# A change to a kernel

A Trainium2 kernel in Tile. Each change is traced through the code before it is run; then its result is given, and at the end why.

## The inputs

From the reference program:

~~~python
D_MODEL = 1024
BATCH = 1
SEQ = 256
DEPTH = 2
N_MIXERS = 4
RMS_EPS = 1e-6
LN_EPS = 1e-5
NEG_INF = -1e30
BIG = 1e9
D_FF = -(-8 * D_MODEL // (3 * 256)) * 256
CONV_WIDTH = 31
NSA_HEAD_DIM = 64
NSA_HEADS = D_MODEL // NSA_HEAD_DIM
NSA_KV_GROUPS = 4
NSA_CMP_BLOCK = 32
NSA_CMP_STRIDE = 16
NSA_SLC_BLOCK = 64
NSA_TOP_N = 16
NSA_LOCAL_BLOCKS = 2
NSA_WINDOW = 512
NSA_Q_CHUNK = 32
NSA_PROJ = NSA_HEADS * NSA_HEAD_DIM + 6 * NSA_KV_GROUPS * NSA_HEAD_DIM + 3 * NSA_HEADS
ROPE_THETA = 500000.0
ROPE_DIMS = NSA_HEAD_DIM // 4
S5_GROUP = 16
S5_STATE = 64
S5_N_GROUPS = D_MODEL // S5_GROUP
POOL_WINDOWS = (2, 4, 8, 16)
POOL_GROUP = D_MODEL // len(POOL_WINDOWS)
N_A_LAYERS = DEPTH // 2
N_B_LAYERS = DEPTH - N_A_LAYERS
N_META = 16
EPS = 1e-6
NEG_INF_2 = -1e30
D_FF_2 = 2816
GLA_HEADS = 4
GLA_DK = D_MODEL // 2 // GLA_HEADS
GLA_DV = D_MODEL // GLA_HEADS
GLA_QK = GLA_HEADS * GLA_DK
GLA_V = GLA_HEADS * GLA_DV
GLA_RANK = 16
GLA_TAU = 16.0
CHUNK = 64
N_Q_HEADS = 16
def setup_inputs(seed=0):
    out = dict(first_inputs(seed))
    for name, value in second_inputs(seed + 1).items():
        if name != "x":
            out[name + "_2"] = value
    return out
def setup_inputs(seed=0):
    import zlib
    import numpy as np
    out = dict(_drawn_inputs(seed))
    spreads = {}
    factors = {'nsa_q_gain': 8.0,
     'nsa_k_gain': 8.0,
     'nsa_cmp_pos': 6.304,
     'nsa_cmp_b1': 5.514,
     'gla_norm_2': 14.813,
     'kv_norm_2': 14.544,
     'swa_sinks_2': 48.154}
    for name, (base, spread) in spreads.items():
        noise = np.random.default_rng([zlib.crc32(name.encode()), seed]).standard_normal(out[name].shape)
        drawn = base * np.exp(spread * noise) if base else spread * noise
        out[name] = __import__('jax').numpy.asarray(drawn.astype(out[name].dtype))
    for name, factor in factors.items():
        out[name] = (out[name] * factor).astype(out[name].dtype)
    return out
~~~

## The kernel

This version passes the check below. Parts that the changes do not touch are left out, as marked.

~~~python
import math
from contextlib import ExitStack, contextmanager, nullcontext
import numpy as np
import concourse.bacc as _bacc
import concourse.bass as bass
import concourse.tile as tile
from concourse import mybir
F32 = mybir.dt.float32
F32R = mybir.dt.float32r
BF16 = mybir.dt.bfloat16
I32 = mybir.dt.int32
AF = mybir.ActivationFunctionType
ALU = mybir.AluOpType
AX = mybir.AxisListType
PSUM = bass.MemoryType.PSUM
P = 128
D = 1024
KD = D // P
SEQ = 256
NM = 16
L2 = SEQ + NM
FF = 2816
MF = FF // P
UW = 2048
CW = 31
EPS = 1e-6
LN_EPS = 1e-5
NEG = -1e30
def fm_units(w, order=None):
    k, m = w.shape
    t = w.reshape(k // P, P, m // P, P)
    if order is not None:
        t = t[:, :, order]
    t = t.transpose(2, 0, 1, 3).reshape(-1, UW // P, P, P)
    return np.ascontiguousarray(t.transpose(0, 2, 1, 3).reshape(-1, P, UW))
def tm_units(w):
    k, m = w.shape
    t = w.reshape(k // 512, 4, P, m // 512, 512).transpose(3, 0, 2, 1, 4)
    return np.ascontiguousarray(t.reshape(-1, P, UW))
def out_units(w):
    w = w.reshape(2, 2, 4, 64, D).transpose(0, 2, 1, 3, 4).reshape(2, 512, D)
    return [fm_units(x) for x in w]
def pairs(n):
    return [i // 2 + (i % 2) * (n // 2) for i in range(n)]
def cols(v):
    v = np.asarray(v)
    return np.moveaxis(v.reshape(v.shape[:-1] + (v.shape[-1] // P, P)), -1, 0)
# ... lines 48 to 105 left out
def shape_consts():
# ... lines 107 to 135 left out
    o["rep"] = np.tile(np.eye(16, dtype=f), (1, 8))
    o["trig"] = np.ascontiguousarray(np.broadcast_to(tab, (P, 16)))
    return o
TAPS = {
    0: (("dve", 0, 16), ("pool", 16, 31)),
    1: (("dve", 0, 31),),
    2: (("pool", 0, 31),),
    3: (("dve", 0, 31),),
    4: (("dve", 0, 31),),
    5: (("pool", 0, 23), ("dve", 23, 31)),
    6: (("pe", 0, 31),),
    7: (("pe", 0, 12), ("dve", 12, 24), ("pool", 24, 31)),
}
BANKS = dict.fromkeys("abcd", 2)
COMMON = ("fg", "fs", "fu", "sq", "sqacc", "rv", "ry", "rq", "r", "rr", "rtok", "pv", "tl")
class Pre:
    def __init__(self, b, src, gi, T, cols=None):
        self.b, self.src, self.gi, self.T, self.cols = b, src, gi, T, cols
        self.hi, self.lo, self.acc, self.k = [], [], None, 0
    def feed(self):
        b, k, T = self.b, self.k, self.T
        nc = b.nc
        s = self.src[k]
        hi = b.t(b.gp, [P, L2], F32R, "ghi")[:, :T]
        lo = b.t(b.gp, [P, L2], F32R, "glo")[:, :T]
        g = b.gains[:, self.gi, k:k + 1]
        i = nc.scalar.activation(hi, s, AF.Copy, scale=g)
        self.last = i, nc.vector.scalar_tensor_tensor(lo, s, g, hi.bitcast(F32), op0=ALU.mult, op1=ALU.subtract)
        self.hi.append(hi)
        self.lo.append(lo)
        sq = b.small("sq", bufs=3)[:, :T]
        nc.scalar.activation(sq, s, AF.Square)
# ... lines 168 to 172 left out
            self.r = b.rsqrt(self.acc, T, b.eps)
        else:
            self.r = b.small("rtok", 4)[:, :len(self.cols)]
            b.pow_rsqrt(self.r, self.acc, len(self.cols), 1.0)
    def all(self):
        for _ in range(KD):
            self.feed()
        return self
class LazyJobs:
    def __init__(self, makers):
        self.makers, self.made = makers, {}
    def __len__(self):
        return len(self.makers)
    def __getitem__(self, i):
        if i not in self.made:
            self.made[i] = self.makers[i]()
        return self.made[i]
NSA_PLAN = (28, 10, 10, 12, 12, 12, 12, 16, 8, 12, 12, 4, 0, 0, 0, 0, 2, 4, 0, 9, 0, 9, 2, 0, 0, 2, 4, 4, 2)
NSA_EVENTS = (("w0", 2), ("w1", 2), ("kv2", 4), ("kv0", 7), ("c0", 9), ("c1", 9), ("c", 11), ("q1", 10), ("p01", 12),
              ("p00", 12), ("f01", 14), ("d01", 15), ("f00", 15), ("d00", 17), ("p11", 14), ("p10", 17), ("f11", 21),
              ("f10", 23), ("d11", 27), ("d10", 28))
SWA_PLAN = (24, 6, 8, 10, 0, 0, 0, 0, 0, 0, 10, 2, 8, 8, 12)
SWA_EVENTS = (("q1", 4), ("m11", 5), ("m10", 5), ("f01", 7), ("d01", 8), ("f00", 8), ("d00", 10), ("f11", 13), ("d11", 16),
              ("f10", 15), ("d10", 16))
GLA_PLAN = (25, 4, 12, 12, 12)
NBG = 4
SLAG = 3
NLAG = 3
BGA = 2
BGD = 4
BGPOOL = False
NP = 1
NDUM = 20
NWARM = 28
class B:
    def __init__(self, tc, nc, a, ctx):
        self.tc, self.nc, self.a = tc, nc, a
        pool = lambda **k: ctx.enter_context(tc.tile_pool(**k))
        self.cp = pool(name="const", bufs=1)
        self.wp = pool(name="w", bufs=3)
        self.hp = pool(name="h", bufs=1)
        self.gp = pool(name="g", bufs=KD)
        self.sp = pool(name="small", bufs=1)
        self.pp = pool(name="ps", bufs=1, space=PSUM)
        self.nu = 0
        self.cur = None
        self.n = 0
        self.fence = None
        self.pin = False
        self.ahead, self.slow = [], False
    def name(self, s):
        self.n += 1
        return f"{s}_{self.n}"
    def t(self, pool, shape, dt=F32, tag=None, **k):
        return pool.tile(shape, dt, tag=tag, name=self.name(tag), **k)
    def small(self, tag, n=L2, dt=F32, **k):
        return self.t(self.sp if tag in COMMON else self.ph, [P, n], dt, tag, **k)
    def big(self, *shape, tag="big", dt=F32, parts=P):
        return self.t(self.bp, [P] + list(shape), dt, tag, bufs=self.nbig[tag])[:parts]
    @contextmanager
    def phase(self, name, psum, **nbig):
        with ExitStack() as ctx:
            pool = lambda **k: ctx.enter_context(self.tc.tile_pool(reuse_waits="tile", **k))
            self.nps, self.nbig = psum, nbig
            self.nth = {}
            self.bp = pool(name=name + "_big", bufs=1)
            self.ph = pool(name=name + "_ph", bufs=2)
            yield
    def ps(self, use="pm"):
        n = self.nth.get(use, 0)
        self.nth[use] = n + 1
        groups = self.nps[use]
        tag = groups[n % len(groups)]
        return self.t(self.pp, [P, 512], F32, "ps" + tag, bufs=BANKS[tag])
    def after(self, i):
        return nullcontext() if i is None else self.tc.issue_after(i.ins)
    def pe(self, fn, *a, **k):
        with self.after(self.pe_last if self.pin else None):
            i = fn(*a, **k)
        if self.pin:
            self.pe_last = i
        return i
    def mm(self, *a, **k):
        return self.pe(self.nc.tensor.matmul, *a, **k)
    @contextmanager
    def pinned(self):
        self.pin, self.pe_last = True, None
        yield
        self.pin = self.slow = False
    def consts(self):
        nc = self.nc
        c = self.cp
        self.h = []
        self.gains = self.t(c, [P, 17, KD], tag="gains")
        nc.scalar.dma_start(self.gains, self.a["gains"])
        for i, q in enumerate((nc.sync, nc.scalar)):
            h = self.t(self.hp, [P, 4, L2], tag=f"h{i}")
            q.dma_start(h, self.a["hT"][:, i])
            self.h += [h[:, k] for k in range(4)]
        self.eps = self.t(c, [P, 1], tag="eps")
        nc.gpsimd.memset(self.eps, EPS)
        self.table(self.eps)
        self.idle = self.t(c, [P, 2 * P], BF16, "idle")
        nc.gpsimd.memset(self.idle, 0.0)
        self.keep_clock(NWARM)
        self.convc = self.small("convc", 36 * KD, bufs=1)
        self.ident = self.t(c, [P, P], tag="ident")
        self.mean = self.t(c, [P, P], tag="mean")
        nc.gpsimd.memset(self.mean, 1.0 / D)
        self.lneps = self.t(c, [P, 1], tag="lneps")
        nc.gpsimd.memset(self.lneps, LN_EPS)
        self.mcol = self.t(c, [P, 1], tag="mcol")
        nc.gpsimd.memset(self.mcol, 1.0 / D)
        self.mhalf = self.t(c, [P, 16], tag="mhalf")
        nc.gpsimd.memset(self.mhalf, -0.5)
# ... lines 288 to 304 left out
        nc.gpsimd.tensor_copy(self.identb, self.ident)
        self.attmask = self.t(c, [P, 272], I32, "attmask")
        nc.sync.dma_start(self.attmask, self.a["attmask"])
        self.meandv = self.t(c, [P, P], tag="meandv")
        nc.gpsimd.memset(self.meandv, 1.0 / 256)
        self.reset = self.t(c, [P, L2], tag="reset")
        nc.gpsimd.memset(self.reset, 1.0)
        for i in (0, 16, 80, 144, 208):
            nc.gpsimd.memset(self.reset[:, i:i + 1], 0.0)
    def fetch(self, cols=UW, src=None):
        nc = self.nc
        order = ()
        if self.fence is not None:
            self.fence[0] -= 1
            if self.fence[0] < 0:
                order = self.fence[1]
                self.fence = None
        raw = self.t(self.wp, [P, cols], F32, "raw")
        hi = self.t(self.wp, [P, cols], F32R, "whi")
        lo = self.t(self.wp, [P, cols], F32R, "wlo")
        if src is None:
            src = self.a["wall"][self.nu]
            self.nu += 1
        nc.sync.dma_start(raw, src)
        eng = nc.gpsimd if self.slow and BGPOOL else nc.vector
        def piece(i, n, wide):
            def f(*after):
                with ExitStack() as ctx:
                    for x in after + tuple(order):
                        ctx.enter_context(self.after(x))
                    q = slice(i * n, (i + 1) * n)
                    if wide:
                        nc.scalar.activation(hi[:, q], raw[:, q], AF.Copy)
                    else:
                        eng.tensor_sub(lo[:, q], raw[:, q], hi[:, q].bitcast(F32))
            return f
        work = []
        if self.slow:
            na = cols // BGA
            nd = cols // BGD
            for i in range(BGA):
                work += [piece(i, na, True)] + [piece(j, nd, False) for j in range(i * BGD // BGA, (i + 1) * BGD // BGA)]
        else:
            for i in range(2):
                work += [piece(i, cols // 2, True), piece(2 * i, cols // 4, False), piece(2 * i + 1, cols // 4, False)]
        return hi, lo, work
    def unit(self, *what):
        u = self.ahead.pop(0) if self.ahead else self.fetch(*what)
        while u[2]:
            u[2].pop(0)()
        if self.pin:
            while len(self.ahead) < 2:
                self.ahead.append(self.fetch())
                if not self.slow:
                    self.background(6)
        return u[:2]
    def background(self, n, *after):
        for u in self.ahead:
            while u[2] and n:
                u[2].pop(0)(*after)
                n -= 1
    def raw(self, pieces):
        raw = self.t(self.wp, [P, UW], F32, "raw")
        w = UW // pieces
        for i in range(pieces):
            self.nc.sync.dma_start(raw[:, i * w:(i + 1) * w], self.a["wall"][self.nu][:, i * w:(i + 1) * w])
        self.nu += 1
        return raw
    def wtile(self):
        if self.cur is None or self.cur[2] == UW // P:
            hi, lo = self.unit()
            self.cur = [hi, lo, 0]
        i = self.cur[2]
        self.cur[2] += 1
        return self.cur[0][:, i * P:(i + 1) * P], self.cur[1][:, i * P:(i + 1) * P]
    def linear(self, nm, nk, T, xhi, xlo, evac):
        nc = self.nc
        for m in range(nm):
            ps = self.ps()
            for k in range(nk):
                hi, lo = self.wtile()
                nc.tensor.matmul(ps[:, :T], lhsT=hi, rhs=xhi[k], start=(k == 0), stop=False)
                nc.tensor.matmul(ps[:, :T], lhsT=hi, rhs=xlo[k], start=False, stop=False)
                nc.tensor.matmul(ps[:, :T], lhsT=lo, rhs=xhi[k], start=False, stop=(k == nk - 1))
            evac(m, ps[:, :T])
    def split(self, hi, lo, src):
        i = self.nc.scalar.activation(hi, src, AF.Copy)
        return i, self.nc.vector.tensor_sub(lo, src, hi.bitcast(F32))
    def acc_mean(self, acc, s, k, T, cols=None):
        nc = self.nc
# ... lines 395 to 400 left out
        if cols is not None:
            ps = self.ps("aux")[:, :len(cols)]
            for i, c in enumerate(cols):
                nc.tensor.matmul(ps[:, i:i + 1], lhsT=acc[:, c:c + P], rhs=self.mcol, start=True, stop=False)
                nc.tensor.matmul(ps[:, i:i + 1], lhsT=s[:, c:c + P], rhs=self.mcol, start=False, stop=True)
            return ps
        ps = self.ps("aux")[:, :T]
        nc.tensor.matmul(ps, lhsT=self.mean, rhs=acc, start=True, stop=False)
        self.last_mean = nc.tensor.matmul(ps, lhsT=self.mean, rhs=s, start=False, stop=True)
        return ps
    def keep_clock(self, n, after=None):
        ps = self.ps("aux")
        with self.after(after):
            for i in range(n):
                self.nc.tensor.matmul(ps[:, :2 * P], lhsT=self.idle[:, :P], rhs=self.idle, start=(i == 0), stop=(i == n - 1))
    def table(self, after, fn=AF.Abs_reciprocal_sqrt):
        t = self.small("tl", 1)
        return self.nc.scalar.activation(t, after[:, :1], fn)
    def rsqrt(self, ps, T, eps, tag="r", half=1.0):
        nc = self.nc
        y = self.small("ry")[:, :T]
        nc.scalar.activation(y, ps, AF.Abs_reciprocal_sqrt, bias=eps, scale=1.0)
# ... lines 423 to 428 left out
        r = self.small(tag)[:, :T]
        nc.vector.scalar_tensor_tensor(r, q, 1.5 * half, y, op0=ALU.add, op1=ALU.mult)
        return r
    def pow_rsqrt(self, out, src, n, scale):
        nc = self.nc
        v = self.small("pv", 16)[:, :n]
        nc.vector.tensor_scalar(v, src, scale, EPS, op0=ALU.mult, op1=ALU.add)
        nc.gpsimd.tensor_tensor(out=out, in0=v, in1=self.mhalf[:, :n], op=ALU.pow)
    def residual(self, src, T, pre):
        nc = self.nc
        def done(m, ps):
            nc.vector.tensor_add(src[m], src[m], ps)
            pre.feed()
        return done
    def postnorm(self, src, gi, T, half, then):
        nc = self.nc
        st = {"acc": None, "y": []}
        def done(m, ps, part=None):
# ... lines 447 to 454 left out
            nc.scalar.activation(sq, ps, AF.Square)
            nc.vector.tensor_scalar(y, ps, self.gains[:, gi, m:m + 1], None, op0=ALU.mult)
            if m == 0:
                self.table(y)
# ... lines 459 to 464 left out
            for k in range(KD):
# ... lines 466 to 468 left out
                i = then(k)
                if k == 3 and i is not None:
                    self.fence = [2, i]
        return done
    def ffn(self, pre, done):
        nc = self.nc
        T = pre.T
# ... lines 476 to 479 left out
        def evac(m, ps):
# ... lines 481 to 491 left out
            nc.vector.tensor_mul(u, ps, st["s"])
            hi, lo = big[0][:, i % 4, :T], big[1][:, i % 4, :T]
            self.split(hi, lo, u)
            hhi.append(hi)
            hlo.append(lo)
        self.linear(2 * MF, KD, T, pre.hi, pre.lo, evac)
        self.linear(KD, MF, T, hhi, hlo, done)
    def conv(self, src, done):
        nc = self.nc
        T = SEQ
        H = CW - 1
# ... lines 503 to 513 left out
        for i, eng in enumerate((nc.gpsimd, nc.vector)):
# ... lines 515 to 522 left out
        ms = self.ps("aux")[:, :T]
# ... lines 524 to 530 left out
        def taps_dve(c, j0, j1, bias):
            u = us[c]
            acc = self.big(T, tag="cy")
            if bias:
                nc.vector.tensor_scalar(acc, u[:, j0:j0 + T], wd[:, c, j0:j0 + 1], cc[:, 2, c:c + 1],
                                        op0=ALU.mult, op1=ALU.add)
            else:
                nc.vector.tensor_scalar(acc, u[:, j0:j0 + T], wd[:, c, j0:j0 + 1], None, op0=ALU.mult)
            for j in range(j0 + 1, j1):
                nc.vector.scalar_tensor_tensor(acc, u[:, j:j + T], wd[:, c, j:j + 1], acc, op0=ALU.mult, op1=ALU.add)
            return acc
        def taps_pool(c, j0, j1, bias):
            u = us[c]
            acc = self.big(T, tag="cy")
            if bias:
                nc.scalar.activation(acc, u[:, j0:j0 + T], AF.Identity, bias=cc[:, 2, c:c + 1], scale=wd[:, c, j0:j0 + 1])
            else:
                nc.scalar.activation(acc, u[:, j0:j0 + T], AF.Copy, scale=wd[:, c, j0:j0 + 1])
            for j in range(j0 + 1, j1):
                pr = self.big(T, tag="pr")
                nc.scalar.activation(pr, u[:, j:j + T], AF.Copy, scale=wd[:, c, j:j + 1])
                nc.gpsimd.tensor_add(acc, acc, pr)
            return acc
        def taps_pe(c, j0, j1, bias):
            ps = self.ps("tap")[:, :T]
            for j in range(j0, j1):
                nc.tensor.matmul(ps, lhsT=diag[c, j], rhs=us[c][:, j:j + T], start=(j == j0), stop=(j == j1 - 1))
            o = self.big(T, tag="cy")
            if bias:
                nc.scalar.activation(o, ps, AF.Identity, bias=cc[:, 2, c:c + 1], scale=1.0)
            else:
                nc.vector.tensor_copy(o, ps)
            return o
# ... lines 564 to 566 left out
        def taps(c, engines):
            for i, (e, j0, j1) in enumerate(TAPS[c]):
                if e in engines:
                    parts[c, i] = fn[e](c, j0, j1, i == 0)
# ... lines 571 to 613 left out
        mu = self.ps("aux")[:, :T]
        for k in range(KD):
            nc.tensor.matmul(mu, lhsT=self.mean, rhs=y[k], start=(k == 0), stop=(k == KD - 1))
        var = self.ps("aux")[:, :T]
# ... lines 618 to 637 left out
    def trig_tables(self):
        nc = self.nc
        v = nc.vector
        MG = float(1.5 * 2 ** 23)
# ... lines 642 to 661 left out
        def frac(o, i):
            y = self.small("ty", 8 * 3 * n, bufs=1)[:, :i.shape[1]]
            v.tensor_scalar(y, i, MG, None, op0=ALU.add)
            v.tensor_scalar(y, y, -MG, None, op0=ALU.add)
            v.tensor_sub(o, i, y)
# ... lines 667 to 669 left out
        two = self.small("ttwo", 2 * n, bufs=1)
# ... lines 671 to 675 left out
        nc.scalar.activation(cs, two, AF.Sin, scale=2.0 * math.pi)
# ... lines 677 to 683 left out
        self.rope = [out[:, tb] for tb in range(2)]
    def apply_rope(self, eng, x, nh, tab):
        a = self.small("ra", 128)[:, :nh * 16].rearrange("p (h d) -> p h d", d=16)
        b = self.small("rb", 128)[:, :nh * 16].rearrange("p (h d) -> p h d", d=16)
        bc = lambda i, lo, n: tab[:, i:i + 1, lo:lo + n].to_broadcast([P, nh, n])
        eng.tensor_mul(a, x[:, :, :16], bc(0, 0, 16))
        eng.tensor_mul(b[:, :, :8], x[:, :, 8:16], bc(1, 0, 8))
        eng.tensor_mul(b[:, :, 8:], x[:, :, :8], bc(1, 8, 8))
        eng.tensor_add(x[:, :, :16], a, b)
    def tm_chunk(self, cols, xhi, xlo, evac):
        ps = [self.ps() for _ in cols]
# ... lines 695 to 705 left out
    def fm_chunk(self, nm, nk, T, xhi, xlo, evac):
        for m in range(nm):
            ps = self.ps()[:, :T]
            for k in range(nk):
                whi, wlo = self.wtile()
                for n, (w, x) in enumerate(((whi, xhi[k]), (whi, xlo[k]), (wlo, xhi[k]))):
                    self.mm(ps, lhsT=w, rhs=x, start=(k + n == 0), stop=(k - nk + n == 1))
                    if k - nk + n == 1:
                        evac(m, ps)
                    yield
    def out_chunk(self, x, T, done):
        return self.fm_chunk(KD, 4, T, *[[t[:, k, :T] for k in range(4)] for t in x], done)
    def fill(self, n):
        while n > 0 and self.chunks:
            name, chunk, price = self.chunks[0]
            if next(chunk, self) is self:
                self.chunks.pop(0)
            else:
                n -= price
    def need(self, name):
        while any(c[0] == name for c in self.chunks):
            self.fill(0.1)
        for f in self.left.pop(name, ()):
            f()
    def leave(self, name, f):
        self.left.setdefault(name, []).append(f)
    def head_norm(self, x, nh, gain):
        nc = self.nc
        sq = self.small("hsq", 512, bufs=1)[:, :nh * 64].rearrange("p (h d) -> p h d", d=64)
        nc.scalar.activation(sq, x, AF.Square)
        ss = self.small("hss", 16)[:, :nh]
        nc.vector.tensor_reduce(ss, sq, axis=AX.X, op=ALU.add)
        f = self.small("hf", 16)[:, :nh]
        self.pow_rsqrt(f, ss, nh, 1.0 / 64)
        nc.vector.tensor_mul(x, x, f.unsqueeze(2).to_broadcast([P, nh, 64]))
        nc.vector.tensor_mul(x, x, gain[:, None, :].to_broadcast([P, nh, 64]))
    def transposes(self, ins, evac, width=P, use="tp"):
        nc = self.nc
        ps = self.ps(use)
        for i, s in enumerate(ins):
            n = s.shape[0]
            f = 1
            for d in s.shape[1:]:
                f *= d
            self.pe(nc.tensor.transpose, ps[:f, i * width:i * width + n], s, self.ident[:n, :n])
        evac(ps)
    def q_block(self, name, ps, scale, gain, tab, dst, f=None):
# ... lines 753 to 788 left out
        def turn(j, s):
            p = ps_.pop((j, s))
            pT = pTs[j, s] = self.big(2, 2 * P, tag="pT")
            def evac(t):
                t = t.rearrange("p (f t) -> p f t", f=2)
                if s:
                    nc.scalar.activation(pT, t, AF.Copy)
                else:
                    nc.vector.tensor_copy(pT, t)
            self.transposes([p[:, i, f * P:(f + 1) * P] if jobs[j][1] else p[:, 2 * f + i]
                             for f in range(2) for i in range(2)], evac)
        def outputs(j):
            half, tb, i0, q, k, v, masks, softmax, last = jobs[j]
            first = (half, tb) not in out
            if first:
                out[half, tb] = self.ps("o").rearrange("p (j t) -> p j t", j=4)
            o = out[half, tb]
            for f in range(2):
                js = slice(i0, i0 + 2) if tb else slice(2 * f, 2 * f + 2)
                for s in range(2):
                    self.mm(o[64 * s:64 * s + 64, js].rearrange("p j t -> p (j t)"), lhsT=v(f if tb else 0, 2 * half + s),
                            rhs=pTs[j, s][:, f], start=(first and f == 0), stop=False)
            if last:
                finish((half, tb), o)
        self.slow = True
# ... lines 814 to 832 left out
        self.slow = False
    @staticmethod
    def units():
        return ((1, 0), (1, 2), (0, 0))
    def normalise(self, p, rc, pool):
        if pool >= NP:
            self.nc.gpsimd.tensor_mul(p, p, rc.unsqueeze(2).to_broadcast(list(p.shape)))
            return
        for i in range(p.shape[1]):
            self.nc.vector.tensor_scalar(p[:, i], p[:, i], rc[:, i:i + 1], None, op0=ALU.mult)
    def few_T(self, p):
        pT = self.small("cpT", P)
        self.transposes([p.rearrange("p h n -> p (h n)")], lambda t: self.nc.scalar.activation(pT, t[:, :P], AF.Copy))
        return pT
    def few_keys(self, o, pT, v):
        for j in range(4):
            self.mm(o[:, j], lhsT=v[:, j], rhs=pT, start=False, stop=(j == 3))
    def few_values(self, v, src):
        self.nc.vector.tensor_mul(v, src, self.headmask.unsqueeze(2).to_broadcast([P, 8, 64]))
    def heads_done(self, o, st, half, tb):
        if tb:
            st[half] = [self.big(4, SEQ, tag="kT", dt=F32R) for _ in range(2)]
        hi, lo = [t[:, :, tb * P:(tb + 1) * P] for t in st[half]]
        self.split(hi, lo, o)
    def nsa(self, pre, done):
        nc = self.nc
        cols = (P, 0)
        T = pre.T
        G = 4
# ... lines 862 to 898 left out
                def put(c, copy):
                    def f(t):
                        t = t.rearrange("p (g t) -> p g t", g=G)
                        n = P - 16 * tb
                        copy(kT[0, c][:64, :, tb * P:tb * P + n], t[:64, :, :n])
                        n = 16 - 16 * tb
                        copy(kT[0, c][64:, :, tb * P - 16 + n:tb * P + P - 16], t[64:, :, n:])
                    return f
# ... lines 907 to 911 left out
        def proj_q(half):
            def evac(i, ps):
                tb = 1 - i
                qf[half, tb] = [self.small("qf", 8, bufs=8) for _ in range(2)]
                self.q_block(f"q{half}", ps, rt[:, tb:tb + 1], gain(0), self.rope[tb],
                             qT[half][:, :, tb * P:(tb + 1) * P], qf[half, tb])
            yield from self.tm_chunk(cols, pre.hi, pre.lo, evac)
# ... lines 919 to 934 left out
            def evac(t):
                for tb in range(2):
                    gt = gate[tb] = self.small("gate", 48)
                    nc.vector.tensor_scalar(gt, t[:, 48 * tb:48 * tb + 48], nrt[:, tb:tb + 1], 80.0, op0=ALU.mult, op1=ALU.min)
                    nc.scalar.activation(gt, gt, AF.Exp)
                    nc.vector.tensor_scalar(gt, gt, 1.0, None, op0=ALU.add)
                    nc.vector.reciprocal(gt, gt)
            self.leave("gates", lambda: self.transposes([raw[:, c:c + P] for c in (0, P)], evac, width=48, use="misc"))
        cmpd = {}
        def compress_1(c):
            w1 = cmpd["w1", c] = self.big(16, 64, tag="w1")
            nc.sync.dma_start(w1.rearrange("p a b -> p (a b)"), self.a["nsa_w1"][:, 1024 * c:1024 * c + 1024])
# ... lines 947 to 986 left out
        def cmp_probs(half, tb):
# ... lines 988 to 1002 left out
            sm = self.small("cm", 8)
            nc.vector.tensor_reduce(sm, s, axis=AX.X, op=ALU.add)
            nc.vector.reciprocal(sm, sm)
            nc.vector.tensor_mul(sm, sm, gate[tb][:, 8 * half:8 * half + 8])
# ... lines 1007 to 1009 left out
        def few(half, tb):
            cmpd[half, tb] = self.few_T(cmpd[half, tb])
        def softmax(b, half, tb):
            def f(ps, p, hs, pool):
                n = p.shape[1]
                up, down = qf[half, tb]
                m = self.small("am", 4, bufs=6)[:, :n]
                nc.vector.tensor_reduce(m, ps, axis=AX.X, op=ALU.max)
                i0 = nc.vector.tensor_mul(m, m, down[:, hs])
                rc = self.small("arc", 4, bufs=4)[:, :n]
                for i in range(n):
                    i1 = nc.scalar.activation(p[:, i], ps[:, i], AF.Exp, bias=m[:, i:i + 1],
                                              scale=up[:, hs.start + i:hs.start + i + 1], accum_out=rc[:, i:i + 1])
                def post():
                    nc.vector.reciprocal(rc, rc)
                    nc.vector.tensor_mul(rc, rc, gate[tb][:, 16 * b + 8 * half:16 * b + 8 * half + 8][:, hs])
                    self.normalise(p, rc, pool)
                return i0, i1, post
            return f
        def job(half, b, u):
            tb, i0 = u
            return (half, tb, i0, qT[half], kT[b][:, half], lambda kb, g: va[b][:, kb, g],
                    [None] * tb + [self.masks[:, :P]], softmax(b, half, tb), b == 2 and i0 == 2 * tb)
        st = {}
        banks = {}
        def finish(half, tb):
            o = banks.pop((half, tb))
            self.few_keys(o, cmpd[half, tb], cmpd["v"][:, half])
            self.heads_done(o, st, half, tb)
            if (half, tb) == (0, 0):
                self.chunks.append(("out", self.out_chunk(st[0], T, lambda m, ps: nc.vector.tensor_add(
                    pre.src[m], pre.src[m], ps)), 0.5))
# ... lines 1042 to 1070 left out
    def gla(self, pre, done):
        nc = self.nc
        H = 4
        T = pre.T
        xhi, xlo = pre.hi, pre.lo
        r = pre.r
        bg, gh = self.gla_c[:, :4], self.gla_c[:, 4:6]
# ... lines 1078 to 1080 left out
        E = [self.big(H, L2) for _ in range(3)]
        dd = self.big(H, L2)
        dec = self.small("dec", H * 5, bufs=1).rearrange("p (h c) -> p h c", h=H)
        ls = self.big(H, L2)
        lr = self.small("lr", bufs=1)[:16, :T]
        def r_evac(m, ps):
            nc.vector.tensor_mul(sr[m // 4][:, m % 4], ps, r)
        def start():
            ws = [self.unit(KD * P, self.a["gla_lr"]), self.unit()]
            ps = [self.ps("gx")[:, :T] for _ in range(3)]
            for k in range(KD):
                for i in range(3):
                    j = k if i < 2 else KD + k
                    whi, wlo = [w[:, j * P:j * P + P] for w in ws[i > 0]]
                    for n, (w, x) in enumerate(((whi, xhi[k]), (whi, xlo[k]), (wlo, xhi[k]))):
                        self.mm(ps[i], lhsT=w, rhs=x, start=(k + n == 0), stop=(k + n == KD + 1))
            nc.vector.tensor_mul(lr, ps[0][:16], r[:16])
            for m in range(2):
                r_evac(m, ps[1 + m])
        def gates():
            for h in range(H):
                ps = self.ps("gx")[:, :T]
                self.mm(ps, lhsT=self.gla_wg[:, h * P:h * P + P], rhs=lr, start=True, stop=True)
                nc.scalar.activation(ls[:, h], ps, AF.Abs, bias=bg[:, h:h + 1], scale=1.0)
                nc.vector.tensor_scalar(bc[:, h], ps, bg[:, h:h + 1], 0.0, op0=ALU.add, op1=ALU.min)
            for h in range(H):
                nc.scalar.activation(ls[:, h], ls[:, h], AF.Exp, scale=-1.0)
                nc.scalar.activation(ls[:, h], ls[:, h], AF.Ln, bias=1.0, scale=1.0)
                nc.vector.tensor_sub(ls[:, h], bc[:, h], ls[:, h])
                nc.vector.tensor_tensor_scan(bc[:, h], self.reset[:, :T], ls[:, h], 0.0, op0=ALU.mult, op1=ALU.add)
                nc.gpsimd.tensor_sub(dd[:, h, :16], bc[:, h, 15:16].to_broadcast([P, 16]), bc[:, h, :16])
                b3 = bc[:, h, 16:].rearrange("p (c t) -> p c t", t=64)
                nc.gpsimd.tensor_sub(dd[:, h, 16:].rearrange("p (c t) -> p c t", t=64),
                                     b3[:, :, 63:64].to_broadcast([P, 4, 64]), b3)
                for i, (s_, sc) in enumerate(((bc, 1 / 16), (bc, -1 / 16), (dd, 1 / 16))):
                    last = nc.scalar.activation(E[i][:, h], s_[:, h], AF.Exp, scale=sc)
                nc.gpsimd.tensor_copy(dec[:, h, :1], E[0][:, h, 15:16])
                nc.gpsimd.tensor_copy(dec[:, h, 1:], E[0][:, h, 16:].rearrange("p (c t) -> p c t", t=64)[:, :, 63])
                for i in range(3):
                    nc.gpsimd.tensor_mul(E[i][:, h], E[i][:, h], r)
            return last
        sts = [{} for _ in range(H)]
        def project(h):
            st = sts[h]
            def evac(m, ps):
                if m == 0:
                    st["ke"] = self.small("gke")
                    nc.vector.tensor_mul(st["ke"], ps, E[2][:, h])
                    st["k"] = self.small("gk")
                    nc.vector.tensor_mul(st["k"], ps, E[1][:, h])
                elif m == 1:
                    st["q"] = self.small("gq")
                    nc.vector.scalar_tensor_tensor(st["q"], ps, float(128 ** -0.5), E[0][:, h], op0=ALU.mult, op1=ALU.mult)
                else:
                    v = st[f"v{m - 2}"] = self.small(f"gv{m - 2}")
                    nc.vector.tensor_mul(v, ps, r)
            return self.fm_chunk(4, KD, T, xhi, xlo, evac)
        def turn(h):
            st = sts[h]
            vt = st["vt"] = self.small("gvt", 512).rearrange("p (b j d) -> p b j d", b=2, j=2)
            kt = st["kt"] = self.small("gkt", 256).rearrange("p (b d) -> p b d", b=2)
            mt = st["mt"] = self.small("gmt", 384, bufs=1)[:16].rearrange("p (j d) -> p j d", j=3)
            ps = self.ps("gx").rearrange("p (b j d) -> p b j d", b=2, j=2)
            pk = self.ps("gx")[:, :256].rearrange("p (b d) -> p b d", b=2)
            pm = self.ps("gx")[:16, :384].rearrange("p (j d) -> p j d", j=3)
            for j, x in ((2, st["ke"]), (0, st["v0"]), (1, st["v1"])):
                for b, c in enumerate(blocks):
                    self.pe(nc.tensor.transpose, ps[:, b, j] if j < 2 else pk[:, b], x[:, c:c + P], self.ident)
                self.pe(nc.tensor.transpose, pm[:, j], x[:, :16], self.ident)
            nc.scalar.activation(kt, pk, AF.Copy)
            nc.scalar.activation(vt, ps, AF.Copy)
            nc.vector.tensor_copy(mt, pm)
        def inside(h):
            st = sts[h]
            q, k = st["q"], st["k"]
            pa = self.ps("gx")[:, :272]
            for b, c in enumerate(blocks):
                self.mm(pa[:, b * P:(b + 1) * P], lhsT=k[:, c:c + P], rhs=q[:, c:c + P], start=True, stop=True)
            self.mm(pa[:16, 256:], lhsT=k[:, :16], rhs=q[:, :16], start=True, stop=True)
            at = st["at"] = self.small("gat")
            nc.gpsimd.memset(at, 0.0)
            nc.vector.copy_predicated(at[:, :256], self.attmask[:, :256], pa[:, :256])
            nc.vector.copy_predicated(at[:16, 256:], self.attmask[:16, 256:], pa[:16, 256:])
        def states(h):
            st = sts[h]
            kt, vt, mt = st["kt"], st["vt"], st["mt"]
            S = st["S"] = []
            for n, (b, p0) in enumerate(((None, 0), (0, 0), (0, 64), (1, 0))):
                if n % 2 == 0:
                    both = self.ps("gx").rearrange("p (i d) -> p i d", i=2)
                pkv = both[:, n % 2]
                if n == 0:
                    self.mm(pkv, lhsT=mt[:, 2], rhs=mt[:, :2].rearrange("p j d -> p (j d)"), start=True, stop=True)
                else:
                    self.mm(pkv, lhsT=kt[p0:p0 + 64, b], rhs=vt[p0:p0 + 64, b].rearrange("p j d -> p (j d)"),
                            start=True, stop=True)
                s = self.small("gS", 256, bufs=5)
                if n == 0:
                    nc.vector.tensor_copy(s, pkv)
                else:
                    nc.vector.scalar_tensor_tensor(s, S[-1], dec[:, h, n:n + 1], pkv, op0=ALU.mult, op1=ALU.add)
                S.append(s)
        def outputs(h):
            st = sts[h]
            q, vt, mt, at, S = [st[n] for n in ("q", "vt", "mt", "at", "S")]
            st["po"], st["sq"] = [], []
            for j in range(2):
                o = self.ps("gx")[:, :T]
                self.mm(o[:, :16], lhsT=mt[:, j], rhs=at[:16, 256:], start=True, stop=True)
                for b, c in enumerate(blocks):
                    self.mm(o[:, c:c + P], lhsT=vt[:, b, j], rhs=at[:, b * P:(b + 1) * P], start=True, stop=False)
                    for i in range(2):
                        cc = c + 64 * i
                        self.mm(o[:, cc:cc + 64], lhsT=S[2 * b + i][:, j * P:(j + 1) * P],
                                rhs=q[:, cc:cc + 64], start=False, stop=(i == 1))
                sq = self.small("sq", bufs=3)[:, :T]
                nc.scalar.activation(sq, o, AF.Square)
                st["po"].append(o)
                st["sq"].append(sq)
        ob = []
        def normed(h):
            st = sts[h]
            ms = self.ps("aux")[:, :T]
            for j in range(2):
                self.mm(ms, lhsT=self.meandv, rhs=st["sq"][j], start=(j == 0), stop=(j == 1))
            rr = self.rsqrt(ms, T, self.eps, tag="rr")
            if h % 2 == 0:
                ob.append([self.big(4, L2, dt=F32R) for _ in range(2)])
            for j in range(2):
                i = 2 * (h % 2) + j
                u = self.small("go", bufs=4)[:, :T]
                nc.vector.scalar_tensor_tensor(u, st["po"][j], gh[:, j:j + 1], rr, op0=ALU.mult, op1=ALU.mult)
                nc.vector.tensor_mul(u, u, sr[h // 2][:, i])
                self.split(ob[-1][0][:, i], ob[-1][1][:, i], u)
        part = [self.big(4, L2, tag="y") for _ in range(2)]
        self.left = {}
        with self.pinned():
            start()
            self.chunks = [("r", self.fm_chunk(6, KD, T, xhi, xlo, lambda m, ps: r_evac(m + 2, ps)), 0.53)]
            self.chunks += [(f"p{h}", project(h), 0.53) for h in range(H)]
            with self.after(self.last_rsqrt):
                nc.scalar.preload_act_table_set("natural_log_exp_and_others")
            self.fill(GLA_PLAN[0])
            last = gates()
            self.need("r")
            with self.after(last):
                for t in sr:
                    nc.scalar.activation(t, t, AF.Silu)
            for h in range(H):
                self.need(f"p{h}")
                if h == 3:
                    self.chunks.append(("out", self.out_chunk(ob[0], T, lambda m, ps: nc.scalar.activation(
                        part[m // 4][:, m % 4], ps, AF.Copy)), 0.53))
                self.fill(GLA_PLAN[1])
                turn(h)
                inside(h)
                self.fill(GLA_PLAN[2])
                states(h)
                self.fill(GLA_PLAN[3])
                outputs(h)
                self.fill(GLA_PLAN[4])
                normed(h)
            self.need("out")
        for _ in self.out_chunk(ob[1], T, lambda m, ps: done(m, ps, part[m // 4][:, m % 4])):
            pass
    def shared_kv(self, pre):
        nc = self.nc
        G = 4
        rt = pre.r
        rope = self.rope2.rearrange("p (b i d) -> p b i d", b=3, i=2)
        kT = self.t(self.kvp, [P, 2, 2, P], tag="skT")
        kM = self.t(self.kvp, [P, 2, 2, 16], tag="skM")
        v = self.t(self.kvp, [P, 2, G, 64], tag="sv")
# ... lines 1254 to 1258 left out
        def evac(i, ps):
# ... lines 1260 to 1266 left out
            def put(t):
                t = t[:, :2 * n].rearrange("p (g n) -> p g n", g=2)
                if i < 2:
                    nc.vector.tensor_copy(kT[:, :, i], t)
                    return
                for s in range(2):
                    pr = slice(64 * s, 64 * s + 64)
                    nc.vector.tensor_copy(kM[pr, :, s], t[pr])
            self.leave("k", lambda: self.transposes(
                [k[:n, 2 * g:2 * g + 2].rearrange("p h d -> p (h d)") for g in range(2)], put, width=n, use="misc"))
        for _ in self.tm_chunk(pre.cols, pre.hi, pre.lo, evac):
            pass
        self.chunks = []
        self.need("k")
        pr = self.ps("misc")[:, :256]
        nc.tensor.matmul(pr, lhsT=self.rep, rhs=vm.rearrange("p g d -> p (g d)"), start=True, stop=True)
        for half in range(2):
            for j in range(4):
# ... lines 1285 to 1287 left out
    def swa(self, pre, done):
        nc = self.nc
        cols = (P, 0)
        T = pre.T
# ... lines 1292 to 1297 left out
        def meta_scores(half, tb):
            ps = self.ps("misc")[:, :128].rearrange("p (j s n) -> p s j n", s=2, n=16)
            for j in range(4):
                self.mm(ps[:, :, j], lhsT=qT[half][:, j, tb * P:(tb + 1) * P], rhs=kM[:, half], start=True, stop=True)
            s = self.small("ms", 128, bufs=4).rearrange("p (h n) -> p h n", n=16)
            for g in range(2):
                nc.vector.tensor_scalar(s[:, 4 * g:4 * g + 4], ps[:, g], 0.125, None, op0=ALU.mult)
            m = self.small("mm", 8, bufs=4)
            nc.vector.tensor_reduce(m, s, axis=AX.X, op=ALU.max)
            nc.vector.tensor_max(m, m, self.sinks[:, 8 * half:8 * half + 8])
            nc.gpsimd.tensor_scalar(m, m, -1.0, None, op0=ALU.mult)
            sm[half, tb] = s, m
            pm[half, tb] = self.small("pm", 128, bufs=4).rearrange("p (h n) -> p h n", n=16)
        def softmax(half, tb):
            def f(ps, p, hs, pool):
                s, mm = sm[half, tb]
                n = p.shape[1]
                m = self.small("am", 4, bufs=6)[:, :n]
                nc.vector.tensor_reduce(m, ps, axis=AX.X, op=ALU.max)
                nm = self.small("anm", 4, bufs=6)[:, :n]
                i0 = nc.vector.scalar_tensor_tensor(nm, m, -0.125, mm[:, hs], op0=ALU.mult, op1=ALU.min)
                rc = self.small("arc", 4, bufs=4)[:, :n]
                for i in range(n):
                    nc.scalar.activation(p[:, i], ps[:, i], AF.Exp, bias=nm[:, i:i + 1], scale=0.125,
                                         accum_out=rc[:, i:i + 1])
                e = self.small("cs", 68, bufs=4)[:, :n * 17].rearrange("p (h n) -> p h n", n=17)
                nc.gpsimd.tensor_add(e[:, :, :16], s[:, hs], nm.unsqueeze(2).to_broadcast([P, n, 16]))
                nc.gpsimd.tensor_add(e[:, :, 16], self.sinks[:, 8 * half:8 * half + 8][:, hs], nm)
                i1 = nc.scalar.activation(e, e, AF.Exp)
                def post():
                    es = self.small("aes", 4, bufs=4)[:, :n]
                    nc.vector.tensor_reduce(es, e, axis=AX.X, op=ALU.add)
                    nc.vector.tensor_add(rc, rc, es)
                    nc.vector.reciprocal(rc, rc)
                    self.normalise(p, rc, pool)
                    nc.gpsimd.tensor_mul(pm[half, tb][:, hs], e[:, :, :16], rc.unsqueeze(2).to_broadcast([P, n, 16]))
                return i0, i1, post
            return f
        def job(half, u):
            tb, i0 = u
            return (half, tb, i0, qT[half], kT[:, half].rearrange("p b t -> p (b t)"), lambda kb, g: v[:, kb, g],
                    [self.masks[:, P:]] * tb + [self.masks[:, :P]], softmax(half, tb), i0 == 2 * tb)
        banks = {}
        def finish(half, tb):
            o = banks.pop((half, tb))
            self.few_keys(o, pm[half, tb], vM[:, half])
            self.heads_done(o, st, half, tb)
            if (half, tb) == (0, 0):
                self.chunks.append(("out", self.out_chunk(st[0], T, lambda m, ps: nc.scalar.activation(
                    part[m // 4][:, m % 4], ps, AF.Copy)), 0.5))
        def proj_q(half):
            def evac(i, ps):
                tb = 1 - i
                self.q_block(f"q{half}", ps, rt[:, tb:tb + 1], None, rope[:, tb], qT[half][:, :, tb * P:(tb + 1) * P])
            yield from self.tm_chunk(cols, pre.hi, pre.lo, evac)
        self.left = {}
        self.chunks = [("q0", proj_q(0), 1), ("q1", proj_q(1), 1)]
# ... lines 1355 to 1374 left out
    def all(self, ctx):
        nc = self.nc
        lin = dict(pm="aabbcc", aux="d")
        att = dict(pm="b", tp="c", sc="a", o="d", aux="d", misc="c")
        with self.phase("conv", dict(pm="aabb", tap="c", aux="d"), u=8, cy=11, pr=4, dg=41, chi=8, clo=8):
            self.consts()
            src = [h[:, NM:] for h in self.h]
# ... lines 1382 to 1403 left out
        self.kvp = ctx.enter_context(self.tc.tile_pool(name="skv", bufs=1, reuse_waits="tile"))
# ... lines 1405 to 1413 left out
        def finish(k):
            (nc.sync if k % 2 else nc.scalar).dma_start(self.a["out"][k], src[k])
        with self.phase("m1b", lin, big=12, y=2):
            self.ffn(p10, self.postnorm(src, 15, SEQ, 0.5, finish))
def build(tc, nc, a):
    with ExitStack() as ctx:
        B(tc, nc, a, ctx).all(ctx)
def kernel(**inputs):
    from concourse.bass_utils import run_bass_kernel_spmd
    arrays = layout({k: np.asarray(v) for k, v in inputs.items()})
    nc = _bacc.Bacc("TRN2", target_bir_lowering=False, num_devices=1)
    a = {n: nc.dram_tensor(n, v.shape, mybir.dt.from_np(v.dtype), kind="ExternalInput").ap() for n, v in arrays.items()}
    a["out"] = nc.dram_tensor("out", (KD, P, SEQ), F32, kind="ExternalOutput").ap()
    with tile.TileContext(nc, schedule_with_timeline_sim=True) as tc:
        build(tc, nc, a)
    r = run_bass_kernel_spmd(nc, [arrays], core_ids=[0])
    out = np.asarray(r.results[0]["out"]).reshape(D, SEQ)
    return np.ascontiguousarray(out.T)[None]
~~~

## The check

Each version is built for the chip and then run in the instruction-level simulator with its race detector on. The run must end, and the outputs must be finite and agree with the reference within bounds. A version can fail by a data race, a semaphore race, a deadlock, NaN or inf, wrong values, a read of memory that it has not written, or a refusal by the build. The simulator fills memory that was never written with NaN and refuses most reads of bytes that still belong to an earlier tile. Tile gives a tile its slot at its first write; tiles of one tag take their slots in the order in which the code first writes them, while other ready work may be reordered; a deadlock over slots is found when the kernel is built.

## Change 1, to the kernel above

~~~diff
--- before.py
+++ after.py
@@ -194,13 +194,14 @@
 SWA_PLAN = (24, 6, 8, 10, 0, 0, 0, 0, 0, 0, 10, 2, 8, 8, 12)
 SWA_EVENTS = (("q1", 4), ("m11", 5), ("m10", 5), ("f01", 7), ("d01", 8), ("f00", 8), ("d00", 10), ("f11", 13), ("d11", 16),
               ("f10", 15), ("d10", 16))
-GLA_PLAN = (25, 4, 12, 12, 12)
+GLA_PLAN = (29, 4, 11, 10, 4)
 NBG = 4
 SLAG = 3
 NLAG = 3
 BGA = 2
 BGD = 4
-BGPOOL = False
+GLA_POOL = 0
+GLA_POOL0 = 3
 NP = 1
 NDUM = 20
 NWARM = 28
@@ -219,7 +220,7 @@
         self.n = 0
         self.fence = None
         self.pin = False
-        self.ahead, self.slow = [], False
+        self.ahead, self.slow, self.pool = [], False, 0
     def name(self, s):
         self.n += 1
         return f"{s}_{self.n}"
@@ -259,6 +260,7 @@
         self.pin, self.pe_last = True, None
         yield
         self.pin = self.slow = False
+        self.pool = 0
     def consts(self):
         nc = self.nc
         c = self.cp
@@ -326,7 +328,7 @@
             src = self.a["wall"][self.nu]
             self.nu += 1
         nc.sync.dma_start(raw, src)
-        eng = nc.gpsimd if self.slow and BGPOOL else nc.vector
+        pool = self.pool
         def piece(i, n, wide):
             def f(*after):
                 with ExitStack() as ctx:
@@ -336,7 +338,7 @@
                     if wide:
                         nc.scalar.activation(hi[:, q], raw[:, q], AF.Copy)
                     else:
-                        eng.tensor_sub(lo[:, q], raw[:, q], hi[:, q].bitcast(F32))
+                        (nc.gpsimd if i < pool else nc.vector).tensor_sub(lo[:, q], raw[:, q], hi[:, q].bitcast(F32))
             return f
         work = []
         if self.slow:
@@ -1165,20 +1167,22 @@
             st = sts[h]
             kt, vt, mt = st["kt"], st["vt"], st["mt"]
             S = st["S"] = []
+            pkv = []
             for n, (b, p0) in enumerate(((None, 0), (0, 0), (0, 64), (1, 0))):
                 if n % 2 == 0:
                     both = self.ps("gx").rearrange("p (i d) -> p i d", i=2)
-                pkv = both[:, n % 2]
+                pkv.append(both[:, n % 2])
                 if n == 0:
-                    self.mm(pkv, lhsT=mt[:, 2], rhs=mt[:, :2].rearrange("p j d -> p (j d)"), start=True, stop=True)
+                    self.mm(pkv[n], lhsT=mt[:, 2], rhs=mt[:, :2].rearrange("p j d -> p (j d)"), start=True, stop=True)
                 else:
-                    self.mm(pkv, lhsT=kt[p0:p0 + 64, b], rhs=vt[p0:p0 + 64, b].rearrange("p j d -> p (j d)"),
+                    self.mm(pkv[n], lhsT=kt[p0:p0 + 64, b], rhs=vt[p0:p0 + 64, b].rearrange("p j d -> p (j d)"),
                             start=True, stop=True)
+            for n in range(4):
                 s = self.small("gS", 256, bufs=5)
                 if n == 0:
-                    nc.vector.tensor_copy(s, pkv)
+                    nc.vector.tensor_copy(s, pkv[n])
                 else:
-                    nc.vector.scalar_tensor_tensor(s, S[-1], dec[:, h, n:n + 1], pkv, op0=ALU.mult, op1=ALU.add)
+                    nc.vector.scalar_tensor_tensor(s, S[-1], dec[:, h, n:n + 1], pkv[n], op0=ALU.mult, op1=ALU.add)
                 S.append(s)
         def outputs(h):
             st = sts[h]
@@ -1215,6 +1219,7 @@
         part = [self.big(4, L2, tag="y") for _ in range(2)]
         self.left = {}
         with self.pinned():
+            self.pool = GLA_POOL0
             start()
             self.chunks = [("r", self.fm_chunk(6, KD, T, xhi, xlo, lambda m, ps: r_evac(m + 2, ps)), 0.53)]
             self.chunks += [(f"p{h}", project(h), 0.53) for h in range(H)]
@@ -1226,6 +1231,7 @@
             with self.after(last):
                 for t in sr:
                     nc.scalar.activation(t, t, AF.Silu)
+            self.pool = GLA_POOL
             for h in range(H):
                 self.need(f"p{h}")
                 if h == 3:
~~~

### Trace

1. The hunks, in order.
- `GLA_PLAN` becomes (29, 4, 11, 10, 4): the number of projection matmuls that `fill` issues between the GLA stages.
- `BGPOOL` goes; `GLA_POOL = 0` and `GLA_POOL0 = 3` come.
- `self.pool` starts at 0 and is reset to 0 at the end of `pinned`.
- `fetch`: the `tensor_sub` into `lo` (tag "wlo", F32R, SBUF) goes to GpSimd for piece index `i < pool`; it reads "raw" and "whi".
- `states`: all four matmuls into two `ps("gx")` tiles come first, then the four VectorE reads into "gS".
- `gla`: `self.pool = 3` before `start()`, 0 before the head loop.

2. Names. The only printed use of `BGPOOL` was the removed `eng` line. `self.pool` is a new attribute; the `pool` names in `__init__` and `phase` are local lambdas and do not collide. `pool = self.pool` is captured at `fetch`, so a unit prefetched under value 3 keeps it.

3. GpSimd pieces. In `gla` nothing printed sets `slow`, so work is `piece(i, cols // 2, True), piece(2 * i, cols // 4, False), piece(2 * i + 1, cols // 4, False)`.
- For cols 2048: ScalarE writes `hi[:, 0:1024]`, pieces 0 and 1 write `lo[:, 0:512]` and `lo[:, 512:1024]`; ScalarE writes `hi[:, 1024:2048]`, pieces 2 and 3 cover the rest. Pieces 0, 1 and 2 run on GpSimd, piece 3 on VectorE.
- For the `gla_lr` unit, cols 1024, the quarters are 256 wide.
- Does each read follow its write? Each `hi` half is traced before the quarters that read it, the quarters are disjoint, and Tile places the cross-engine semaphores. The coverage of `lo` is unchanged.
- All operands are SBUF, so the ban on PSUM for GpSimd is not touched.
- Is an F32R output legal on GpSimd? The Trainium skill does not say. The old code held such a path, `nc.gpsimd if self.slow and BGPOOL`, but switched off. This stays an open risk of refusal, with no printed rule behind it.
- GpSimd neighbours include `tensor_sub(dd...)`, `tensor_copy(dec...)` and `tensor_mul(E[i]...)` in `gates`. They use other tiles.

4. The plan. `fill` only advances generators in `self.chunks`, and `need(f"p{h}")` drains head h's projection before `turn(h)`.
- Each yield costs 0.53: `fill(29)` gives about 55 steps, `fill(11)` 21, `fill(10)` 19, `fill(4)` 8.
- The 38 steps inside one head's loop (8 + 21 + 19 + 8 = 56 with all four fills) stay below the 96 steps of `project` (4 x 8 x 3). The sum of all four fills is 56, not 38; against 76 before it is smaller, so less of head h+1 runs early.
- Could evac of head h+1 demand a third "gke" or "gq" slot? The pool has `bufs=2`, and at most heads h and h+1 are live. Fewer early steps lower the pressure.
- For h = 3 the "out" chunk has 8 x 4 x 3 = 96 steps; `need("out")` drains the remainder. No data changes.

5. `states`, run by hand. Tile A is allocated at n = 0, tile B at n = 2, each one full bank of 512 fp32 columns.
- n = 0: `lhsT=mt[:, 2]`, partitions 0 to 15, writes A columns 0:256 on 128 partitions.
- n = 1: `kt[0:64, 0]`, rows 0 to 63, writes A columns 256:512.
- n = 2: `kt[64:128, 0]`, rows 64 to 127, writes B columns 0:256.
- n = 3: `kt[0:64, 1]`, rows 0 to 63, writes B columns 256:512.

6. Does the second `start=True` in a bank damage the first result? The Trainium skill, "PSUM — Partial Sum Buffer", states that the first-matmul flag clears the written-bits of the bank and leaves the data. Each matmul here is `start=True, stop=True`, nothing accumulates later, and VectorE reads the data of columns 0:256 intact.

7. Slots. Both A and B are now written before either is read. `BANKS` gives every tag 2 slots. The GLA phase's map for "gx" is in lines left out. Even with one tag, A and B need two slots, whose earlier holders (from `turn` and `inside`) are released by copies that depend on nothing in `states`. "gS" has `bufs=5` with four tiles per head in the same order as before. No cycle shows.

8. What ordered n = 2 and n = 3 before? The old order was matmul 2, then `scalar_tensor_tensor(s, S[-1], dec[:, h, 2:3], pkv)` reading B, then matmul 3. Tile serializes accesses of two engines to one bank within a tile. So VectorE waited for matmul 2 to complete, and matmul 3 waited for that read: two semaphore waits lay between the two TensorE writes.

9. What orders them now? The change traces matmul 3 directly after matmul 2, with the VectorE read after both.
- Between them remain queue order and the `issue_after` edge from `pe`, which carries no semaphore.
- Matmul 2 uses array rows 64 to 127 and matmul 3 rows 0 to 63: two different row tiles of the same 64-row mode. The Trainium skill, "TensorE: Matmul & The Clock Gate", states that the row position follows the operands' start partition and that matmuls in distinct row groups run concurrently, starting a few nanoseconds apart. In-order start and end does not stop them overlapping.
- Both write bank B on all four quadrants, 256 columns each. The Trainium skill, "PSUM — Partial Sum Buffer", states that different row tiles may not access one bank at the same time, that software must synchronise them, and that such a pair raised the collision error at four or more columns per matmul. Disjoint columns do not help.
- Tile gives two TensorE instructions queue order only, which does not cover writes across row tiles. No printed line inserts a wait. This is an unordered bank conflict, present for every head, first at h = 0.

10. Tile A for comparison. n = 0 and n = 1 both start at row 0, so their row groups overlap and they do not form that concurrent pair. Matmuls 1 and 2 sit in different row tiles but write different live tiles, hence different banks.

11. Weighing. The plan and the slot counts show no fault. The GpSimd F32R output would be met first, at build, but no printed rule refuses it, so it is only possible. The loss of the wait between matmul 2 (`kt[64:128, 0]`) and matmul 3 (`kt[0:64, 1]`) into one bank holds on every schedule. The forecast is that the build succeeds and the race detector reports a PSUM bank conflict in `states(0)`.

Verdict before the run: it fails with a data race (chance of passing: 14 in 100).

### Result

The version failed with a data race.

~~~text
PsumBankConflict: PSUM bank conflict (core 0): PE WRITE(psa_1645_10784) and the earlier PE WRITE(psa_1645_10784) both use PSUM bank 3, partitions 0-31, and nothing orders them: the earlier instruction is PE instruction #6509 and engine PE is only synchronized with PE instructions through #6482. PSUM collision: two Tensor Engine matmuls from different row tiles (stationary operands at SBUF partitions 64 and 0, tiling mode 64x128) write the same PSUM bank quadrant (partitions 0-127 and 0-127) without ordering. The PE array runs different row tiles of one tiling mode concurrently; on trn2 this is NRT error 1004 (PSUM_COLLISION) at 4 or more fp32 columns per matmul and silently wrong sums at 1-2 columns.
Prior Instruction I-10785 :  PE Matmult out=[dt.float32@psa_1645_10784_set:[[512, 128], [1, 256]]] in=[dt.float32@gvt_1633_10729_set+32768:[[512, 64], [1, 256]], dt.float32@gkt_1634_10730_set+16384:[[256, 64], [1, 128]]] start_tensor_calc=True stop_tensor_calc=True tile_size=(64, 128) tile_position=(64, 0) 
Current Instruction I-10786 :  PE Matmult out=[dt.float32@psa_1645_10784_set+256:[[512, 128], [1, 256]]] in=[dt.float32@gvt_1633_10729_set+256:[[512, 64], [1, 256]], dt.float32@gkt_1634_10730_set+128:[[256, 64], [1, 128]]] start_tensor_calc=True stop_tensor_calc=True tile_size=(64, 128) tile_position=(0, 0)  update:S[PE_49]+=2
~~~

## Trying a fix

Step 9 found it: I-10785 (position 64) and I-10786 (position 0), matmuls 2 and 3 of `states`, write `psa_1645_10784`, bank 3, synchronized only through #6482. Separate banks would keep the row tiles apart; a third "gx" tile supplies one and keeps all four matmuls ahead of the reads.

~~~diff
--- before.py
+++ after.py
@@ -1170,5 +1170,5 @@
             pkv = []
             for n, (b, p0) in enumerate(((None, 0), (0, 0), (0, 64), (1, 0))):
-                if n % 2 == 0:
+                if n != 1:
                     both = self.ps("gx").rearrange("p (i d) -> p i d", i=2)
                 pkv.append(both[:, n % 2])
~~~

Matmuls 2 and 3 now write different live tiles, so different banks; matmuls 0 and 1 keep the shared bank, which the run passed without complaint. Each head takes nine "gx" tiles instead of eight, which shifts the tag rotation. `start` and `turn` already hold three at once, so three should fit, but the left-out map leaves a slot deadlock possible. The F32R output on GpSimd got past the build. Chance of passing: 85 in 100.

The patched version passed the check.

The pass shows that matmuls 2 and 3, now in separate tiles, no longer conflict and that nine "gx" tiles per head fit the left-out map, on which the try's slot estimate was a guess; the patched version was not run on a chip. The patch cures the fault without making matmul 3 wait for the read of matmul 2's result. The first write to the third tile can still wait for the earlier holder of its slot. It gives up one more PSUM slot per head in `states`. The printed code shows no other such pair, and neither the plan nor the GpSimd pieces were tested alone.

## Why change 1 failed

The deciding rule stands in the Trainium skill, "PSUM — Partial Sum Buffer": software must order writes of different row tiles to one bank. Before the change, the VectorE read of `pkv` stood between the two matmuls, so n = 3 waited until n = 2 had completed.

On a chip the fault would be real (not run): message and skill give error 1004 at four or more fp32 columns, and these write 256.

The trace in hindsight. The forecast was right. Step 9 decided it, on the lost wait found in step 8.

Step 4 holds a false count, "The 38 steps inside one head's loop": the four fills give 8 + 21 + 19 + 8 = 56, as the step then corrects. The old figure is 8 + 23 + 23 + 23 = 77, not "76 before". Step 1 is also false where it calls the `GLA_PLAN` entries "the number of projection matmuls": they are budgets from which `fill` takes 0.53 per matmul, as step 4 uses them.

The doubt of step 3 is settled for the build: GpSimd's F32R output was accepted, and the patched version keeps it. The patched version also keeps n = 0 and n = 1 in one tile (step 10). Step 7 rested on the left-out "gx" map.

To carry over. When a change batches matmuls ahead of their PSUM reads, list the neighbouring matmuls that write the same quadrant of one bank and compare their operands' start partitions. If they lie in different row tiles, check whether the moved read was the only wait between them.
